# A change to a kernel

A Trainium2 kernel in raw Bass. Each change is traced through the code before it is run; then its result is given, and at the end why.

## The inputs

From the reference program:

~~~python
D_MODEL = 1024
BATCH = 1
SEQ = 1024
DEPTH = 1
HEAD_DIM = 64
FOX_HEADS = 8
DIL_GROUPS = ((128, 1), (512, 4), (2048, 16))
DIL_HEADS_PER_GROUP = 4
DIL_HEADS = DIL_HEADS_PER_GROUP * len(DIL_GROUPS)
D_FF = 4 * D_MODEL
ROPE_THETA = 500000.0
ROPE_DIM = HEAD_DIM // 4
Q_BLOCK = 128
EPS = 1e-6
NEG_INF = -1e30
FOX_W = FOX_HEADS * HEAD_DIM
DIL_W = DIL_HEADS * HEAD_DIM
DIL_OUT_W = DIL_HEADS_PER_GROUP * HEAD_DIM
IN_SPLIT_SIZES = (FOX_W, FOX_W, FOX_W, FOX_HEADS, DIL_W, DIL_W, DIL_W, D_MODEL, D_MODEL)
D_IN = sum(IN_SPLIT_SIZES)
kernel_name = 'hybrid_fox_dilated_gated_block'
_drawn_inputs = setup_inputs
def setup_inputs(seed: int = 0) -> dict:
    key = jax.random.key(seed)
    ks = jax.random.split(key, 12)
    f32 = jnp.float32
    def nrm(k, shape, fan_in):
        return jax.random.normal(k, shape, f32) * (fan_in ** -0.5)
    return {
        'x': jax.random.normal(ks[0], (BATCH, SEQ, D_MODEL), f32),
        'norm_attn_g': 1.0 + 0.02 * jax.random.normal(ks[1], (DEPTH, D_MODEL), f32),
        'w_in': nrm(ks[2], (DEPTH, D_MODEL, D_IN), D_MODEL),
        'b_forget': 2.0 + 0.5 * jax.random.normal(ks[3], (DEPTH, FOX_HEADS), f32),
        'w_branch_a': nrm(ks[4], (DEPTH, FOX_W, D_MODEL), FOX_W),
        'w_branch_b': nrm(ks[5], (DEPTH, DIL_OUT_W, D_MODEL), DIL_OUT_W),
        'w_out': nrm(ks[6], (DEPTH, D_MODEL, D_MODEL), D_MODEL),
        'norm_mlp_g': 1.0 + 0.02 * jax.random.normal(ks[7], (DEPTH, D_MODEL), f32),
        'w_up': nrm(ks[8], (DEPTH, D_MODEL, D_FF), D_MODEL),
        'w_down': nrm(ks[9], (DEPTH, D_FF, D_MODEL), D_FF),
        'norm_final_g': 1.0 + 0.02 * jax.random.normal(ks[10], (D_MODEL,), f32),
    }
def setup_inputs(seed=0):
    import zlib
    import numpy as np
    out = dict(_drawn_inputs(seed))
    spreads = {}
    factors = {'norm_attn_g': 6.822, 'norm_mlp_g': 8.932, 'norm_final_g': 8.483}
    for name, (base, spread) in spreads.items():
        noise = np.random.default_rng([zlib.crc32(name.encode()), seed]).standard_normal(out[name].shape)
        drawn = base * np.exp(spread * noise) if base else spread * noise
        out[name] = __import__('jax').numpy.asarray(drawn.astype(out[name].dtype))
    for name, factor in factors.items():
        out[name] = (out[name] * factor).astype(out[name].dtype)
    return out
~~~

## The kernel

This version passes the check below. Parts that the changes do not touch are left out, as marked.

~~~python
from contextlib import ExitStack
import concourse.bass as bass
from concourse import mybir
ALU = mybir.AluOpType
ACT = mybir.ActivationFunctionType
BF16 = mybir.dt.bfloat16
F32 = mybir.dt.float32
F32R = mybir.dt.float32r
AX_X = mybir.AxisListType.X
P = 128
D = 1024
S = 1024
KC = D // P
HD = 64
HALF = 512
# ... lines 16 to 19 left out
DILATIONS = (1, 4, 16)
# ... lines 21 to 30 left out
N_DIL = 2 * len(DILATIONS)
N_FOX = FOX_HEADS // 2
N_GATE = KC
CH0 = 1
CH_OUT = CH0 + 3 * (N_DIL + N_FOX + N_GATE)
# ... lines 36 to 61 left out
A_FORMS = [(0, 0), (0, 1), (0, 2), (1, 0), (1, 1)]
for _n in range(1, UP):
    A_FORMS += [(_n + 1, 0), (_n, 2), (_n + 1, 1)]
A_FORMS += [(UP, 2)] + [(u, b) for u in range(UP + 1, N_FORM) for b in range(3)]
A_FORM = {x: i + 1 for i, x in enumerate(A_FORMS)}
H_FORMS = [(w, k) for k in range(3) for w in ("b11", "b21", "t2")]
H_FORMS += [("b11", 3), ("t13", 0), ("t13", 1), ("t13", 2), ("b21", 3), ("t2", 3), ("t13", 3), ("t4b", 0), ("t4b", 1),
            ("t4b", 2), ("t4b", 3)]
H_FORM = {x: i + 1 for i, x in enumerate(H_FORMS)}
Y_ORDER = (4, 5, 6, 7, 0, 1, 2, 3)
D_ORDER = (P1, P6, P2, P5, P7, P4, P3)
D_FORM = {(c, j): 7 * c + i + 1 for c in range(8) for i, j in enumerate(D_ORDER)}
FINAL = [x for n in range(NB - 4, NB + 1) for x in ((n - 1, "22"), (n - 1, "12"), (n - 1, "21"), (n, "11"))
         if NB - 4 <= x[0] < NB]
def final_events(n):
    return [i for i, (q, what) in enumerate(FINAL) if n == (q if what == "11" else q + 1)]
def dn_forms(n):
    early = {UP + 2: [(1, P6)], UP + 3: [(1, P2), (1, P5)], UP + 4: [(1, P7), (1, P4), (1, P3)]}
    if n in early:
        return early[n]
    c, pos = divmod(n - UP, 4)
    c += 1 if pos else 0
    if c < 2 or c > 7:
        return []
# ... lines 86 to 92 stand in the diff
def group_out(t, s):
    return next((g for g, steps in enumerate(group_steps(t)) if s - 1 in steps[-1:]), None)
ROTATE_OPS = {3: (0,), 4: (1,), 5: (2, 3), 6: (4, 5), 7: (6, 7), 9: (8,), 10: (9,), 11: (10, 11),
              12: (12, 13), 13: (14, 15)}
def dil_of(t):
    return DILATIONS[t // 2] if t < N_DIL else None
def query_tile(s):
    return 2 * (s // 4) + s % 2
def head_of(s):
    return s // 2 % 2
def block_keys(B):
    t, b = divmod(B, BLOCKS)
    keys = [[j for j, _ in key_tiles(t, b // 2 * 2 + e)] for e in range(2)]
    both = [j for j in keys[0] if j in keys[1]]
    order = [(j, (0, 1)) for j in both]
    order += [(j, (e,)) for e in range(2) for j in keys[e] if j not in both]
    return min(keys[0] + keys[1]), order
def key_tiles(t, i):
    dil = dil_of(t)
    if dil is None:
        return [(j, "causal" if j == i else None) for j in range(i + 1)]
    if dil == 16:
        return [(i, None)]
    if i % (8 // dil) == 0:
# ... lines 117 to 147 left out
def build(nc, x, g_attn, w_in, b_forget, w_branch, w_out, g_mlp, w_up, w_down, g_final, rope, f_rows, r_rows, x_mid, hidden, out):
# ... lines 149 to 155 left out
    with ExitStack() as ctx:
# ... lines 157 to 168 left out
        tmp = at("tmp", [P, 7, 1024], F32, 168)
# ... lines 170 to 208 left out
        PS = [ctx.enter_context(nc.psum_tensor(f"ps{i}", [P, 1024], F32)) for i in range(4)]
# ... lines 210 to 229 left out
        k_raw, v_raw = tmp[:, 4, :], tmp[:, 5, :]
        rope_c, rope_s = tmp[:, 0, :], tmp[:, 1, :]
# ... lines 232 to 240 left out
        def score_bias(G, n):
            t, s = divmod(G, STEPS)
# ... lines 243 to 247 left out
        stat_nat = tmp[:, 1, 0:192].rearrange("p (w x c) -> p w x c", w=2, c=4)
        neg_nat, sum_nat = (tmp[:, 1, 96 * w:96 * w + 96].rearrange("p (g c) -> p g c", g=3) for w in range(2))
        mix_e = tmp[:, 1, 192:288].rearrange("p (g c) -> p g c", g=3)
        mix_r = tmp[:, 1, 288:384].rearrange("p (g c) -> p g c", g=3)
        top = tmp[:, 1, 384:416]
        lrow = [tmp[0:8, 0, :], tmp[0:8, 1, :], tmp[0:8, 3, :]]
        inv_wide = tmp[:, 5, :]
        def stat(G, w):
            t, s = divmod(G, STEPS)
# ... lines 257 to 261 left out
        def q_raw(t):
            return tmp[:, 2 + t % 2, :]
        def probs(G):
            if G < STEPS * N_DIL:
                return tmp[:, 6, HALF + (G % 2) * 256:HALF + (G % 2 + 1) * 256]
            return tmp[:, G % 2, :]
        br_in = work[:, :].rearrange("p (s k c) -> p s k c", s=2, k=6)
        og = keep[:, 0:6144].rearrange("p (g c) -> p g c", g=3)
        ob = keep[:, 6144:8192]
        kp = keep[:, :].rearrange("p (k c) -> p k c", k=KC)
        gate0 = (tmp[:, 4, :], tmp[:, 2, :])
# ... lines 273 to 286 left out
        def h_tile(k, e):
            return kp[:, k + 4 * e, :] if (k, e) != (3, 1) else tmp[:, 2, :]
# ... lines 289 to 296 left out
        def a_block(q, what):
            if what in ("a11", "a12"):
                return a_raw_t[q % 2][0][:, ("a11", "a12").index(what), :]
            if what in ("s2", "s1"):
                return a_raw_t[q % 2][1][:, ("s2", "s1").index(what), :]
            return third_raw(q)[:, {"a21": 0, "s3": 0, "a22": 1, "s4": 2}[what], :]
        s1 = [kp[:, 0, left], kp[:, 0, right]]
# ... lines 304 to 311 left out
        def dn_tiles(n):
            pos = (n - UP) % 4
            first = pos // 2 * 4 + pos % 2
            return first, first + 2
        def dn_out(n, what):
            return kp[:, dn_tiles(n)[int(what[0]) - 1], (left, right)[int(what[1]) - 1]]
        def to_natural(g, copy, eng):
            eng.wait_ge(lt_done, g + 1)
            dst, src, dil = lrow[g], PS[g][0:8, :], DILATIONS[g]
            if dil > 1:
                dst = dst.rearrange("p (l r) -> p r l", r=dil)
                src = src.rearrange("p (r l) -> p r l", r=dil)
            copy(dst, src).then_inc(lt_out[g], 1)
# ... lines 325 to 385 left out
        spr_out = sem("spr_out")
        comb_ok = sem("comb_ok")
# ... lines 388 to 454 left out
        def _(sp):
            def load_chunk(slot, src, dst=None):
                dst = raw[slot][:, :] if dst is None else dst
                n = src.shape[1] * src.shape[2]
                sp.dma_start(dst[:, 0:n].rearrange("p (k c) -> p k c", k=src.shape[1]), src).then_inc(w_in_s[slot], 16)
# ... lines 460 to 481 left out
            sp.dma_start(tmp[:, 0:2, :], rope).then_inc(rope_in, 16)
            for c in range(2, CH_OUT):
                t, j = divmod(c - CH0, 3)
                t, j = {2: (MIX + 1, 0), 3: (MIX, 2), 4: (MIX + 1, 1)}.get(c - CH0 - 3 * MIX, (t, j))
# ... lines 486 to 489 left out
                if c == CH0 + 5:
# ... lines 491 to 498 left out
                if c == CH0 + 3 * MIX + 5:
# ... lines 500 to 502 left out
                f, rest = divmod(c - (CH0 + 3 * N_DIL + 9), 3)
                if rest == 0 and 0 <= f < N_FOX - 1:
                    spread_inverses(f)
            def xcol(n):
                m = OUT_ORDER[n]
                sp.dma_start(tmp[:, 2 + n % 2, :].rearrange("p (t c) -> p t c", t=8),
# ... lines 509 to 513 left out
            def load_a(q, what):
# ... lines 515 to 517 left out
                else:
                    c, g = divmod(q - UP, 2)
# ... lines 520 to 655 left out
            for n in range(UP + 3, NB):
                c, pos = divmod(n - UP, 4)
# ... lines 658 to 705 left out
        def _(pe):
# ... lines 707 to 749 left out
            def project(u, g, a, b):
                c = CH0 + 3 * u + g // 2
                cols = slice((g % 2) * HALF, (g % 2 + 1) * HALF)
                if a == 0:
                    after(pe, raw_out, 6 * u + g - (1 if u <= N_DIL and g else 0))
                    pe.wait_ge(w_lo, c + 1)
                for n in range(a, b):
                    k, (wp, mp) = n // 3, ((0, 0), (0, 1), (1, 0))[n % 3]
                    ins = pe.matmul(psp(u, g), wsp[c % 2][:, wp, k * P:(k + 1) * P], hspl[:, mp, k, cols],
                                    start=(n == 0), stop=(n == 23), skip_group_check=True)
                if b == 24:
                    ins.then_inc(w_used if g % 2 else half_done, 1)
            def project_part(G, part):
                t, s = divmod(G, STEPS)
                if t < MIX:
                    for g, steps in enumerate(group_steps(t)):
                        if s in steps:
                            per = 24 // len(steps)
                            a = (s - steps[0]) * per
                            project(t + 1, g, a + per * part // 3, a + per * (part + 1) // 3)
            def scores(G):
                t, s = divmod(G, STEPS)
# ... lines 772 to 775 left out
                if G == STEPS * N_DIL + 1:
                    pe.wait_ge(spr_out, 6)
# ... lines 778 to 811 left out
            def values(B):
                t, b = divmod(B, BLOCKS)
# ... lines 814 to 833 left out
            def mixer_steps(first, last):
                for G in range(first, last + 2):
# ... lines 836 to 839 left out
                    if first <= G - 1 < last:
# ... lines 841 to 845 left out
                    if G % 2 and first <= G - 3 < last:
                        if G % STEPS == 1 and first:
                            inverse_rows(G // STEPS - N_DIL - 1)
                        values((G - 3) // 2)
                    if G % STEPS == 1 and G < last:
                        value_transposes(G // STEPS)
            for g in range(6):
                project(0, g, 0, 24)
            pe.wait_ge(fz_ok, 1)
            mixer_steps(0, STEPS * N_DIL)
            project(N_DIL + 1, 0, 0, 8)
            pe.wait_ge(exp_done, STEPS * N_DIL)
            pe.wait_ge(pt_lo, STEPS * N_DIL)
            pe.wait_ge(on_done, BLOCKS * N_DIL)
            for g in range(3):
                for i in range(8):
                    ins = pe.transpose(PS[g][0:8, i * P:(i + 1) * P],
                                       dil_stat[:, 8 * g + i, :, :].rearrange("p w c -> p (w c)"), ident[:])
                ins.then_inc(lt_done, 1)
            project(N_DIL + 1, 0, 8, 16)
            for g in range(3):
                pe.wait_ge(lt_out[g], 1)
                for i in range(8):
                    ins = pe.transpose(pso[:, g * 64 + i * 8:g * 64 + i * 8 + 8], lrow[g][:, i * P:(i + 1) * P],
# ... lines 870 to 885 stand in the diff
                if n >= 2:
                    pe.wait_ge(spr_out, n - 1)
                for half in range(2):
                    cols = slice(half * HALF, (half + 1) * HALF)
                    ins = pe.matmul(PS[n % 2][:, cols], spread[0:8, pair, :], alpha_st[:, g, cols], start=True, stop=True)
                ins.then_inc(spr_done, 1)
            pe.wait_ge(spr_out, 5)
            mixer_steps(STEPS * N_DIL, STEPS * MIX)
            pe.wait_ge(exp_done, STEPS * MIX)
            pe.wait_ge(pt_lo, units_before(STEPS * MIX))
            pe.wait_ge(on_done, BLOCKS * MIX)
            def branches(c):
                split_products(PS[2], w_of(c), lambda part, k: br_in[:, part, k, :], 4)
                split_products(PS[3], lambda part, k: wsp[c % 2][:, part, (4 + k) * P:(5 + k) * P],
                               lambda part, k: br_in[:, part, 4 + k, :], 2).then_inc(w_used, 1)
            C = CH0 + 3 * MIX
            pe.wait_ge(w_lo, C + 3)
            split_products(PS[0], w_of(C + 2), h_at, KC).then_inc(w_used, 1)
            pe.wait_ge(w_lo, C + 4)
            pe.wait_ge(br_lo, 6)
            pe.wait_ge(raw_out, 6 * MIX + 4)
            branches(C + 3)
            pe.wait_ge(w_lo, C + 5)
            split_products(PS[1], w_of(C + 4), h_at, KC).then_inc(w_used, 1)
# ... lines 910 to 912 left out
            with pe.Fori(1, N_GATE // 2) as it:
                for n in range(6):
                    m, j = divmod(n, 3)
                    c = CH0 + 3 * MIX + n
# ... lines 917 to 924 left out
            def x_chunk(n):
# ... lines 926 to 930 left out
                for t in range(8):
                    ins = pe.transpose(PS[2 + n % 2][:, t * P:(t + 1) * P], tmp[:, 2 + n % 2, t * P:(t + 1) * P],
# ... lines 933 to 959 left out
            def mean_square():
                pe.wait_ge(acc_ok, KC + 1)
                pe.wait_ge(xres, KC)
                for i in range(8):
                    ins = pe.matmul(PS[2][:, i:i + 1], tmp[:, 1, i * P:(i + 1) * P], mean_w[:, 0:1], start=True, stop=True)
# ... lines 965 to 977 left out
            def product(n, j):
# ... lines 979 to 1010 left out
                first = j == P1 or j == P5 and n < UP + 4 or j == P2 and n < 2
                o = bank_b(n) if j == P2 else bank_c(n) if j == P5 else bank_e(n) if j == P3 else bank_a(n)
                ks = 2 if down else 4
                for k in range(ks):
# ... lines 1015 to 1017 left out
                    for m, (wp, mp) in enumerate(((0, 0), (0, 1), (1, 0))):
                        ins = pe.matmul(o, a_part(n, j, wp, k), b_block(n, j, mp, k), start=(first and k == 0 and m == 0),
# ... lines 1020 to 1046 left out
        def _(act):
            act.sem_inc(sig_ok, 1)
            chain = [0]
            def link(ins):
                chain[0] += 1
                ins.then_inc(achain, 1)
                act.wait_ge(achain, chain[0])
            def split_hi(c, wait=0):
                act.wait_ge(w_in_s[c % 2], 16 * (c // 2 + 1))
                after(act, w_used, c - 1)
                act.copy(wsp[c % 2][:, 0, :], raw[c % 2][:, :]).then_inc(w_hi, 1)
# ... lines 1058 to 1075 left out
            split_hi(0)
# ... lines 1077 to 1080 left out
            for c in range(4, KC):
                x_hi(0, c)
            square(6)
            square(7)
            root(1)
            split_hi(1)
            for c in range(KC):
                x_hi(1, c)
            act.wait_ge(consts, N_CONST)
            act.copy(spread[:], spread_f[:]).then_inc(spread_ok, 1)
            split_hi(2)
            act.wait_ge(fz_ok, 1)
            fz, fe = forget[:2]
            link(act.activation(fe, fz, ACT.Abs))
            link(act.activation(fe, fe, ACT.Exp, scale=-1.0))
            act.activation(fe, fe, ACT.Ln, bias=1.0).then_inc(fln_ok, 1)
            def group_wait(u, g):
                if g % 2:
                    act.wait_ge(w_used, CH0 + 3 * u + g // 2 + 1)
                else:
                    act.wait_ge(half_done, 3 * u + g // 2 + 1)
            def raw_evacuate(u, g):
                group_wait(u, g)
                if g == 0:
# ... lines 1105 to 1112 stand in the diff
                    if u < N_DIL:
                        act.wait_ge(roped, 16 * u + 16)
                half = g % 2
                if g < 4:
                    dst = (k_raw if g < 2 else q_raw(u))[:, half * HALF:(half + 1) * HALF]
                    src = psp(u, g)
                else:
                    d = dil_of(u) or 1
                    n = HALF // d
                    dst = v_raw.rearrange("p (r l) -> p r l", r=d)[:, :, half * n:(half + 1) * n]
                    src = psp(u, g).rearrange("p (l r) -> p r l", r=d)
                act.copy(dst, src).then_inc(raw_out, 1)
            def k_stack(u, h):
                act.wait_ge(raw_out, 6 * u + 2)
                if u < N_DIL:
                    act.wait_ge(roped, 16 * u + 8)
                after(act, qk_done, STEPS * (u - 1))
                row = 64 * h
                act.copy(ordered(k_st[u % 2][h][row:row + 64], u), natural(k_raw[row:row + 64], u)).then_inc(k_hi, 1)
            def query_hi(B, n):
                t, b = divmod(B, BLOCKS)
                if n == 0:
                    act.wait_ge(raw_out, 6 * t + 4)
                    if t < N_DIL:
                        act.wait_ge(roped, 16 * t + 16)
                    after(act, qk_done, 2 * B - 2)
                row = 64 * (b % 2)
                dst = row if n == 0 else 64 - row
                act.activation(pair_view(q_st(B)[dst:dst + 64, 0, :], t), pair_tokens(q_raw(t)[row:row + 64], t, b // 2),
                               ACT.Copy, scale=-QSCALE).then_inc(q_hi, 1)
            def values_hi(t):
                for bank in range(2):
                    act.wait_ge(vt_done, 2 * t + bank + 1)
                    after(act, pv_done, BLOCKS * t)
                    act.copy(v_part[0][:, 4 * bank:4 * bank + 4, :, :],
                             PS[2][:, bank * HALF:(bank + 1) * HALF].rearrange("p (t h d) -> p t h d", t=4, h=2)
                             ).then_inc(v_hi, 1)
            def exps(G):
                n = len(tiles_of(G))
                act.wait_ge(max_done, G + 1)
                after(act, tr_done, units_before(G - 1))
                act.activation(probs(G)[:, 0:n * P], psc[G % 2][:, 0:n * P], ACT.Exp,
# ... lines 1155 to 1161 stand in the diff
                    after(act, pv_done, G // 2 - 1)
                    act.copy(pt_tiles(G, 0, a, b),
                             PS[2][:, (u % 2) * HALF:(u % 2) * HALF + (b - a) * P].rearrange("p (j c) -> p j c", c=P)
                             ).then_inc(pt_hi, 1)
            def inverse_rows(f):
                act.wait_ge(pv_done, BLOCKS * (N_DIL + f + 1))
                after(act, inv_stored, 16 * f)
                act.copy(inv_rows[0:STEPS, :], inv_bank).then_inc(inv_out, 1)
            def out_part(B):
                row = 64 * (B % 2)
                act.wait_ge(pv_done, B + 1)
                after(act, on_done, B - 1)
                act.copy(o_part[row:row + 64, :], o_bank(B)[64 - row:P - row, :]).then_inc(op_done, 1)
            def mixer_steps(first, last):
                for G in range(first, last + 3):
                    t, s = divmod(G, STEPS)
                    if group_out(t, s) is not None and G < last:
                        raw_evacuate(t + 1, group_out(t, s))
                    if s == 0 and G > first:
                        raw_evacuate(t, 5 if t < MIX else 3)
                    if G % 2 == 0 and first <= G - 4 < last:
                        if s == 2 and first:
                            inverse_rows(t - N_DIL - 1)
                        out_part((G - 4) // 2)
                    if G < last:
                        exps(G)
                    if first <= G - 1 < last:
                        probs_hi(G - 1)
                    if G < last:
                        for B, n in query_ops(G):
# ... lines 1192 to 1203 stand in the diff
                            if s == 13:
                                split_hi(CH0 + 3 * t + 6)
            raw_evacuate(0, 0)
            raw_evacuate(0, 1)
            split_hi(3)
            raw_evacuate(0, 2)
            k_stack(0, 0)
            k_stack(0, 1)
            raw_evacuate(0, 3)
            split_hi(4)
            raw_evacuate(0, 4)
            query_hi(0, 0)
            query_hi(0, 1)
            raw_evacuate(0, 5)
# ... lines 1218 to 1232 stand in the diff
            for k in BR_ORDER:
                src = keep[:, k * 1024:(k + 1) * 1024] if k < 4 else ob[:, (k - 4) * 1024:(k - 3) * 1024]
                if k < 4:
                    act.wait_ge(norm_ok, k + 1)
                act.copy(br_in[:, 0, k, :], src).then_inc(br_hi, 1)
            C = CH0 + 3 * MIX
            split_hi(C + 3)
            act.wait_ge(raw_out, 6 * MIX + 4)
            for x in gate0:
                act.activation(x, x, ACT.Sigmoid).then_inc(sig_ok, 1)
            for n, gate in ((2, 0), (3, None), (4, 1), (5, None)):
                act.wait_ge(w_used, C + n + 1)
                if gate is not None:
                    act.activation(tmp[:, gate, :], PS[gate][:], ACT.Sigmoid).then_inc(sig_ok, 1)
                split_hi(C + n + 2)
            def gates(it, last):
                for n in range(6):
                    m, j = divmod(n, 3)
                    c = CH0 + 3 * MIX + n
                    if j < 2:
                        act.wait_ge(w_used, it * 6 + (c + 1))
                        act.wait_ge(mixed_ok, it * 2 + m + PRIME)
                        act.activation(tmp[:, j, :], PS[j][:], ACT.Sigmoid).then_inc(sig_ok, 1)
                    if last and n == 5:
# ... lines 1257 to 1276 left out
            def square_mid(n):
# ... lines 1278 to 1281 left out
                act.activation(tmp[:, 0, :], kp[:, m, :], ACT.Square).then_inc(sq_ok, 1)
# ... lines 1283 to 1313 left out
            def copy_s1(q):
# ... lines 1315 to 1321 left out
                act.copy(s1[q] if q < 2 else bank_b(q), bank_a(q)).then_inc(s1_ok, 1)
# ... lines 1323 to 1355 left out
            for n in range(KC):
# ... lines 1357 to 1365 left out
                if n + 2 < KC:
                    split_hi(CH_OUT + n + 2)
# ... lines 1368 to 1463 left out
        def _(dve):
# ... lines 1465 to 1467 left out
            def link(ins):
                chain[0] += 1
                ins.then_inc(dchain, 1)
                dve.wait_ge(dchain, chain[0])
            def split_lo(c, half=None):
                cols = slice(0, 1024) if half is None else slice(half * HALF, (half + 1) * HALF)
                dve.wait_ge(w_hi, c + 1)
                ins = dve.tensor_tensor(wsp[c % 2][:, 1, cols], raw[c % 2][:, cols],
                                        wsp[c % 2][:, 0, cols].bitcast(F32), ALU.subtract)
                if half != 0:
                    ins.then_inc(w_lo, 1)
            for half in range(2):
                h4 = slice(4 * half, 4 * half + 4)
                dve.wait_ge(x_sq, 4 * half + 4)
                dve.tensor_scalar(xstat[:, h4], xstat[:, h4], 1.0 / D, EPS, ALU.mult, ALU.add).then_inc(x_st, 1)
# ... lines 1483 to 1485 left out
                for i in range(4):
                    t = 4 * half + i
                    dve.tensor_scalar(x_tile(t), x_tile(t), xrstd[:, t:t + 1], None, ALU.mult).then_inc(x_scaled, 1)
                if half == 0:
                    split_lo(0)
                else:
                    split_lo(1)
                for c in range(KC):
# ... lines 1494 to 1497 left out
                    dve.scalar_tensor_tensor(out=hspl[:, 1, c, cols], in0=bank, scalar=ga_g[:, c:c + 1],
                                             in1=hspl[:, 0, c, cols].bitcast(F32), op0=ALU.mult,
# ... lines 1500 to 1505 left out
            dve.tensor_scalar(fz, PS[2][0:H8, :], bfor[0:H8, :], None, ALU.add).then_inc(fz_ok, 1)
            split_lo(2)
            link(dve.memset(fo, 1.0))
            dve.wait_ge(fln_ok, 1)
            dve.wait_ge(fz_ok, 1)
            link(dve.scalar_tensor_tensor(out=fz, in0=fz, scalar=0.0, in1=fe, op0=ALU.min, op1=ALU.subtract))
            dve.tensor_tensor_scan(fc, fo, fz, 0.0, ALU.mult, ALU.add).then_inc(fcum_ok, 1)
            dve.wait_ge(consts, N_CONST)
            def rotate(u, which, half, n):
                cols = slice(half * HALF, (half + 1) * HALF)
                x = (k_raw, q_raw(u))[which][:, cols]
                other = v_raw[:, cols]
                if n == 0:
# ... lines 1519 to 1522 left out
                    ins = dve.stream_shuffle(other, x, swap)
                else:
                    dve.wait_ge(roped, 16 * u + 8 * which + 4 * half + n)
                    if n == 1:
                        ins = dve.tensor_tensor(x, x, rope_c[:, cols], ALU.mult)
                    elif n == 2:
                        ins = dve.tensor_tensor(other, other, rope_s[:, cols], ALU.mult)
                    else:
                        ins = dve.tensor_tensor(x, x, other, ALU.add)
# ... lines 1532 to 1537 left out
            def query_lo(B, n):
                t, b = divmod(B, BLOCKS)
                row = 64 * (b % 2)
                dst = row if n == 0 else 64 - row
                dve.wait_ge(q_hi, 2 * B + n + 1)
                dve.scalar_tensor_tensor(out=pair_view(q_st(B)[dst:dst + 64, 1, :], t),
                                         in0=pair_tokens(q_raw(t)[row:row + 64], t, b // 2), scalar=-QSCALE,
                                         in1=pair_view(q_st(B)[row:row + 64, 0, :].bitcast(F32), t),
                                         op0=ALU.mult, op1=ALU.subtract).then_inc(q_lo, 1)
# ... lines 1547 to 1552 left out
                                      ALU.subtract).then_inc(v_lo, 1)
            def maxes(G):
                n = len(tiles_of(G))
                dve.wait_ge(qk_done, G + 1)
                if G >= STEPS * N_DIL and G % STEPS == 0:
                    f = G // STEPS - N_DIL
                    dve.wait_ge(fbias_in[f % 2], 32 * (f // 2 + 1))
                sc = psc[G % 2][:, 0:n * P]
                dve.tensor_tensor_reduce(sc, sc, score_bias(G, n), 1.0, FMAX, ALU.add, ALU.min,
                                         stat(G, 0)).then_inc(max_done, 1)
            def probs_lo(G):
                for n, (a, b) in enumerate(units_of(G)):
                    u = units_before(G) + n
                    dve.wait_ge(pt_hi, u + 1)
                    dve.tensor_tensor(pt_tiles(G, 1, a, b),
                                      PS[2][:, (u % 2) * HALF:(u % 2) * HALF + (b - a) * P].rearrange("p (j c) -> p j c", c=P),
                                      pt_tiles(G, 0, a, b).bitcast(F32), ALU.subtract).then_inc(pt_lo, 1)
            def inverses(f):
                dve.wait_ge(exp_done, STEPS * (N_DIL + f + 1))
                cols = slice(f * STEPS, (f + 1) * STEPS)
                dve.reciprocal(rowinv[:, cols], fox_stat[:, 1, cols]).then_inc(inv_done, 1)
            def outs(B):
                t, b = divmod(B, BLOCKS)
                row = 64 * (b % 2)
                dst = og[:, t // 2, (t % 2) * 1024:(t % 2 + 1) * 1024] if t < N_DIL else keep[:, (t - N_DIL) * 1024:(t - N_DIL + 1) * 1024]
# ... lines 1578 to 1583 stand in the diff
                o = keep[:, f * 1024:(f + 1) * 1024]
                dve.tensor_tensor(o, o, inv_wide, ALU.mult).then_inc(norm_ok, 1)
            def side_work(G):
                t, s = divmod(G, STEPS)
                u = t + 1
# ... lines 1589 to 1601 stand in the diff
                    jobs += [lambda n=n: rotate(u, n // 8, n // 4 % 2, n % 4) for n in ROTATE_OPS.get(s, ())]
                return jobs
            def mixer_steps(first, last):
                for G in range(first, last + 3):
                    t, s = divmod(G, STEPS)
                    if G % 2 == 0 and first <= G - 4 < last:
                        outs((G - 4) // 2)
                    jobs = side_work(G) if G < last else []
                    if G < last:
                        maxes(G)
                    for job in jobs[:1]:
                        job()
                    if first <= G - 1 < last:
                        probs_lo(G - 1)
                        if first and G > first and s == 0:
                            inverses(t - N_DIL - 1)
                    if G < last:
                        for B, n in query_ops(G):
                            query_lo(B, n)
                    if s == 1 and G < last:
                        values_lo(t)
                    for job in jobs[1:]:
                        job()
            for n in range(8):
                rotate(0, 0, n // 4, n % 4)
            split_lo(3)
            k_stack(0, 0)
            k_stack(0, 1)
            for n in range(8):
                rotate(0, 1, n // 4, n % 4)
            split_lo(4)
            query_lo(0, 0)
            query_lo(0, 1)
            query_lo(1, 0)
# ... lines 1636 to 1641 stand in the diff
            link(dve.tensor_tensor(top, top, neg_nat[:, 2, :], ALU.min))
            for g in range(3):
                ins = dve.tensor_tensor(mix_e[:, g, :], top, neg_nat[:, g, :], ALU.subtract)
            ins.then_inc(lsub_ok, 1)
            dve.wait_ge(lexp_ok, 1)
            link(dve.tensor_tensor(mix_r, mix_e, sum_nat, ALU.mult))
            link(dve.tensor_tensor(top, mix_r[:, 0, :], mix_r[:, 1, :], ALU.add))
            link(dve.tensor_tensor(top, top, mix_r[:, 2, :], ALU.add))
            link(dve.reciprocal(top, top))
            for g in range(3):
                ins = dve.tensor_tensor(mix_e[:, g, :], mix_e[:, g, :], top, ALU.mult)
            ins.then_inc(alpha_f, 1)
            dve.wait_ge(alpha_f, 1)
            dve.wait_ge(alpha_hi, 1)
            dve.tensor_tensor(alpha_nat[:, :, :, 1, :], mix_e.rearrange("p g (i h) -> p g i h", i=8),
                              alpha_nat[:, :, :, 0, :].bitcast(F32), ALU.subtract).then_inc(alpha_lo, 1)
            dve.wait_ge(at_done, 3)
            dve.tensor_copy(alpha_st[:, 0, :], PS[0][0:8, :]).then_inc(alpha_row[0], 1)
            dve.wait_ge(on_done, BLOCKS * N_DIL)
# ... lines 1661 to 1676 stand in the diff
                if k == N_FOX - 1:
                    normalise(k)
                dve.wait_ge(br_hi, n + 1)
                dve.tensor_tensor(br_in[:, 1, k, :], src, br_in[:, 0, k, :].bitcast(F32), ALU.subtract).then_inc(br_lo, 1)
            C = CH0 + 3 * MIX
            split_lo(C + 3)
            for n in range(2, 6):
                if n in (3, 5):
                    m = n // 4
                    pair = (gate0, (tmp[:, 0, :], tmp[:, 1, :]))[m]
                    dve.wait_ge(w_used, C + n + 1)
                    dve.wait_ge(sig_ok, 2 * m + 2 + PRIME)
                    for a in range(2):
                        dve.tensor_tensor(pair[a], pair[a], PS[2 + a][:], ALU.mult).then_inc(gmul, 1)
                    dve.wait_ge(gmul, 2 * m + 2 + PRIME)
                    dve.tensor_tensor(kp[:, m, :], pair[0], pair[1], ALU.add).then_inc(mixed_ok, 1)
                split_lo(C + n + 2)
            def mixed_lo(c):
                dve.wait_ge(m_hi, c + 1)
                dve.tensor_tensor(hspl[:, 1, c, :], kp[:, c, :], hspl[:, 0, c, :].bitcast(F32), ALU.subtract).then_inc(m_lo, 1)
            def gates(it, last):
                for n in range(6):
                    m, j = divmod(n, 3)
                    c = CH0 + 3 * MIX + n
# ... lines 1701 to 1703 left out
                    if j == 2:
                        dve.wait_ge(w_used, it * 6 + (c + 1))
                        for a in range(2):
                            dve.wait_ge(sig_ok, it * 4 + (2 * m + a + 1) + PRIME)
                            dve.tensor_tensor(tmp[:, a, :], tmp[:, a, :], PS[2 + a][:], ALU.mult).then_inc(gmul, 1)
                        dve.wait_ge(gmul, it * 4 + (2 * m + 2) + PRIME)
                        a0 = it * 2048 + m * 1024
                        dve.tensor_tensor(keep[:, a0:a0 + 1024] if last else keep[:, bass.ds(a0, 1024)], tmp[:, 0, :], tmp[:, 1, :],
                                          ALU.add).then_inc(mixed_ok, 1)
# ... lines 1713 to 1719 left out
            def add(out, a, b, op=ALU.add):
                return dve.tensor_tensor(out, a, b, op)
            def sums(q, ops=(1, 2, 3, 4)):
                a = {x: a_block(q, x) for x in ("a11", "a12", "a21", "a22", "s1", "s2", "s3", "s4")}
                for i in ops:
                    if i == 1:
# ... lines 1726 to 1730 left out
                        ins = add(a["s1"], a["a21"], a["a22"])
                    elif i == 2:
                        dve.wait_ge(a_sum, 4 * q + 1)
                        ins = add(a["s3"], a["a11"], a["a21"], ALU.subtract)
                    elif i == 3:
                        ins = add(a["s2"], a["s1"], a["a11"], ALU.subtract)
                    else:
# ... lines 1738 to 1746 left out
                        ins = add(a["s4"], a["a12"], a["s2"], ALU.subtract)
# ... lines 1748 to 1754 left out
            def h_t2a(k):
                dve.wait_ge(h_scaled, 2 * k + 2)
                add(up_t2[:, 1, k, :], h_tile(k, 1)[:, right], h_tile(k, 0)[:, right], ALU.subtract).then_inc(h_sum, 1)
            def h_t2b(k):
                dve.wait_ge(h_sum, 5 * k + 1)
                add(up_t2[:, 1, k, :], up_t2[:, 1, k, :], h_tile(k, 0)[:, left]).then_inc(h_sum, 1)
            def h_t4(k):
                dve.wait_ge(hf_lo, H_FORM["b21", k])
                dve.wait_ge(h_sum, 5 * k + 2)
                add(h_tile(k, 1)[:, left], h_tile(k, 1)[:, left], up_t2[:, 1, k, :], ALU.subtract).then_inc(h_sum, 1)
            def h_t1(k):
# ... lines 1766 to 1768 left out
                add(t[:, left], t[:, right], t[:, left], ALU.subtract).then_inc(h_sum, 1)
            def h_t3(k):
                dve.wait_ge(h_sum, 5 * k + 4)
                t = h_tile(k, 0)
                add(t[:, right], h_tile(k, 1)[:, right], t[:, right], ALU.subtract).then_inc(h_sum, 1)
            def h_lo(what, k):
# ... lines 1775 to 1782 left out
                if what in ("t13", "t4b"):
                    e = ("t13", "t4b").index(what)
                    t = up_t4b[:, :, :, k, :].rearrange("p a s c -> p s a c") if e else up_t13[k]
                    ins = add(t[:, 1, :, :], h_tile(k, e).rearrange("p (a c) -> p a c", a=2), t[:, 0, :, :].bitcast(F32),
                              ALU.subtract)
                else:
                    ins = add(out[:, 1, k, :], src, out[:, 0, k, :].bitcast(F32), ALU.subtract)
                ins.then_inc(hf_lo, 1)
            def add_square(n):
                dve.wait_ge(sq_ok, n + 1)
                dve.wait_ge(acc_ok, n + 1)
                add(tmp[:, 1, :], tmp[:, 1, :], tmp[:, 0, :]).then_inc(acc_ok, 1)
            def residual(n):
# ... lines 1796 to 1798 left out
                add(kp[:, m, :], kp[:, m, :], PS[n % 2][:]).then_inc(resid, 1)
            dve.memset(tmp[:, 1, :], 0.0).then_inc(acc_ok, 1)
            for n in range(KC - 1):
# ... lines 1802 to 1816 left out
                if n + 2 < KC:
                    split_lo(CH_OUT + n + 2)
# ... lines 1819 to 1835 left out
            dve.tensor_scalar(xstat[:], PS[2][:, 0:8], EPS, None, ALU.add).then_inc(mean_eps, 1)
# ... lines 1837 to 1841 left out
            def up_r11(q):
# ... lines 1843 to 1850 left out
                if q < 2:
                    src = u11[q]
                    dve.wait_ge(s1_ok, q + 1)
                    add(src, bank_b(q), s1[q]).then_inc(c11_ok, 1)
                    dve.wait_ge(c11_ok, q + 1)
                dve.scalar_tensor_tensor(out=u11[q % 2], in0=src, scalar=0.0, in1=rstd_l,
                                         op0=ALU.max, op1=ALU.mult).then_inc(r11_ok, 1)
            def up_c22(q):
# ... lines 1859 to 1863 left out
                add(u22[q % 2], bank_c(q), s3).then_inc(c22_ok, 1)
            def up_r22(q):
                dve.wait_ge(c22_ok, q + 1)
                dve.scalar_tensor_tensor(out=u22[q % 2], in0=u22[q % 2], scalar=0.0, in1=rstd_r,
                                         op0=ALU.max, op1=ALU.mult).then_inc(r22_ok, 1)
            def up_r21(q):
# ... lines 1870 to 1875 left out
                dve.scalar_tensor_tensor(out=u21, in0=bank_a(q), scalar=0.0, in1=rstd_l,
                                         op0=ALU.max, op1=ALU.mult).then_inc(c21_ok, 1)
            def up_c12(q):
# ... lines 1879 to 1881 left out
                add(u12, bank_c(q), s2[q % 2]).then_inc(c12_ok, 1)
            def up_r12(q):
                dve.wait_ge(c12_ok, q + 1)
                dve.scalar_tensor_tensor(out=u12, in0=u12, scalar=0.0, in1=rstd_r,
                                         op0=ALU.max, op1=ALU.mult).then_inc(r12_ok, 1)
            def t_sums(q, ops=(1, 2, 3, 4)):
                for i in ops:
                    if i == 1:
# ... lines 1890 to 1892 left out
                        ins = add(t3, u22[q % 2], u12, ALU.subtract)
                    elif i == 2:
# ... lines 1895 to 1897 left out
                        ins = add(t2, t3, u11[q % 2])
                    elif i == 3:
                        ins = add(u12, u12, u11[q % 2], ALU.subtract)
                    else:
# ... lines 1902 to 1904 left out
                        ins = add(t4, u21, t2, ALU.subtract)
                    ins.then_inc(t_ok, 1)
            def dn_lo(c, j):
                dve.wait_ge(b_hi, D_FORM[c, j])
                add(dn_b[j][:, c % 2, 1, :, :], dn_raw[j][:, c % 2, 1, :, :], dn_b[j][:, c % 2, 0, :, :].bitcast(F32),
                    ALU.subtract).then_inc(b_lo, 1)
            def dn_add(n, what):
# ... lines 1912 to 1917 left out
                add(o, o, bank(n)).then_inc(signal, 1)
            def dn_last(n, what):
# ... lines 1920 to 1925 left out
                add(o, o, bank_c(n)).then_inc(fin12 if what == "12" else fin22, 1)
            def final_sum(i):
# ... lines 1928 to 1930 left out
                if i == 0:
                    dve.wait_ge(gfin_in, 16)
                    link(dve.memset(f_acc[:], 0.0))
                else:
                    dve.wait_ge(facc, i)
                add(f_acc[:, cols], f_acc[:, cols], f_sq[:, i % 4, :]).then_inc(facc, 1)
# ... lines 1937 to 2032 left out
            for part, tiles in enumerate(((4, 5), (6, 7, 0, 1, 2, 3))):
                cols = (slice(4, 8), slice(0, 4))[part]
                dve.wait_ge(fmean, part + 1)
                dve.tensor_scalar(xstat[:, cols], ps_bank(4 + part)[:, cols], EPS, None, ALU.add).then_inc(fmean_out, 1)
# ... lines 2037 to 2039 left out
                for i in tiles:
                    n = Y_ORDER.index(i)
                    dve.wait_ge(ft_done, n + 1)
                    dve.scalar_tensor_tensor(out=y_tile[i], in0=PS[(1, 3, 0)[n % 3]][:], scalar=xrstd[:, i:i + 1],
                                             in1=f_g[:], op0=ALU.mult, op1=ALU.mult).then_inc(y_ok, 1)
# ... lines 2045 to 2083 left out
~~~

## The check

Each version is built for the chip and then run in the instruction-level simulator with its race detector on. The run must end, and the outputs must be finite and agree with the reference within bounds. A version can fail by a data race, a semaphore race, a deadlock, NaN or inf, wrong values, a read of memory that it has not written, or a refusal by the build. The simulator fills memory that was never written with NaN and refuses most reads of bytes that still belong to an earlier tile. The race detector takes semaphore waits and drains, with what follows from them, as order. Queue order serves between TensorE's matmuls and transposes, except in the row-tile case below; on another engine it does not order a compute instruction's write after an earlier compute instruction's read, whatever the distance. It also counts as data races, when nothing orders them, two engines on one PSUM bank and 32-partition quadrant, reads included; two matmuls from different row tiles of one tiling mode into one bank and quadrant; and two Pool instructions in which different Q7 cores both read or both write the same 16 partitions, the cores being counted from each operand's start partition. A wait on an engine's compute instruction covers its earlier compute instructions. Most reads of SBUF or PSUM bytes last written under another tensor's name are refused, padding included.

## Change 1, to the kernel above

~~~diff
--- before.py
+++ after.py
@@ -86,7 +86,7 @@
     return [(c, j) for j in ((P3,), (P1, P6, P2), (P5,), (P7, P4))[pos]]
 def group_steps(t):
     if t == N_DIL:
-        return (), (), (2, 3, 4, 5), (6, 7, 8, 9), (10, 11, 12), (13, 14, 15)
+        return (), (), (), (0, 1, 2), (4, 5, 6, 7, 8, 9), (10, 11, 12, 13, 14, 15)
     if t == MIX - 1:
         return (0, 1, 2, 3), (4, 5, 6, 7), (8, 9, 10, 11), (12, 13, 14, 15)
     return (0, 1, 2), (3, 4, 5), (6, 7, 8), (9, 10, 11), (12, 13), (14, 15)
@@ -870,16 +870,18 @@
                                        ident[0:8, 0:8])
             ins.then_inc(ln_done, 1)
             project(N_DIL + 1, 0, 16, 24)
+            project(N_DIL + 1, 1, 0, 12)
             pe.wait_ge(alpha_lo, 1)
             for g in range(3):
                 for i in range(8):
                     ins = pe.transpose(PS[g][0:8, i * P:(i + 1) * P],
                                        alpha_nat[:, g, i, :, :].rearrange("p s h -> p (s h)").bitcast(F32), ident[:])
                 ins.then_inc(at_done, 1)
+            project(N_DIL + 1, 1, 12, 24)
             pe.wait_ge(spread_ok, 1)
             for n in range(6):
                 g, pair = divmod(n, 2)
-                project(N_DIL + 1, 1, 4 * n, 4 * n + 4)
+                project(N_DIL + 1, 2, 4 * n, 4 * n + 4)
                 pe.wait_ge(alpha_row[g], 1)
                 if n == 1:
                     pe.wait_ge(alpha_row[1], 1)
@@ -1105,8 +1107,6 @@
                     after(act, k_lo, 2 * u)
                 elif g == 2:
                     after(act, q_lo, 2 * BLOCKS * (u - 1))
-                    if u == N_DIL + 1:
-                        act.wait_ge(comb_ok, 1)
                 elif g == 4:
                     after(act, vt_done, 2 * u)
                     after(act, norm_ok, u - 1 - N_DIL)
@@ -1155,7 +1155,7 @@
                                bias=stat(G, 0), scale=-1.0, accum_out=stat(G, 1)).then_inc(exp_done, 1)
             def probs_hi(G):
                 if G // 2 == BLOCKS * N_DIL + 1:
-                    act.wait_ge(comb_ok, 1)
+                    act.wait_ge(comb_ok, 4)
                 for n, (a, b) in enumerate(units_of(G)):
                     u = units_before(G) + n
                     act.wait_ge(tr_done, u + 1)
@@ -1192,12 +1192,12 @@
                             query_hi(B, n)
                         if s == 1:
                             values_hi(t)
-                        if s == (0 if t == N_DIL else 2):
+                        if s == 2 and t != N_DIL:
                             split_hi(CH0 + 3 * t + 4)
                         if t == MIX - 1 and s == 9:
                             split_hi(CH0 + 3 * t + 5)
                         if t + 1 < MIX:
-                            if s == 7:
+                            if s == (2 if t == N_DIL else 7):
                                 split_hi(CH0 + 3 * t + 5)
                             if s in (8, 9):
                                 k_stack(t + 1, s - 8)
@@ -1218,15 +1218,17 @@
             query_hi(1, 0)
             mixer_steps(0, STEPS * N_DIL)
             to_natural(1, lambda dst, src: act.copy(dst, src), act)
-            raw_evacuate(N_DIL + 1, 0)
+            split_hi(CH0 + 3 * N_DIL + 4)
             act.wait_ge(lsub_ok, 1)
             act.activation(mix_e, mix_e, ACT.Exp).then_inc(lexp_ok, 1)
+            raw_evacuate(N_DIL + 1, 0)
             act.wait_ge(alpha_f, 1)
             act.copy(alpha_nat[:, :, :, 0, :], mix_e.rearrange("p g (i h) -> p g i h", i=8)).then_inc(alpha_hi, 1)
             for g in (1, 2):
                 act.wait_ge(at_done, 3)
                 act.copy(alpha_st[:, g, :], PS[g][0:8, :]).then_inc(alpha_row[g], 1)
             raw_evacuate(N_DIL + 1, 1)
+            raw_evacuate(N_DIL + 1, 2)
             mixer_steps(STEPS * N_DIL, STEPS * MIX)
             act.wait_ge(pv_done, BLOCKS * MIX)
             act.wait_ge(on_done, BLOCKS * MIX)
@@ -1578,6 +1580,14 @@
                 dve.wait_ge(op_done, B + 1)
                 dve.tensor_tensor(pair_tokens(dst[row:row + 64], t, b // 2), pair_view(o_bank(B)[row:row + 64, :], t),
                                   pair_view(o_part[row:row + 64, :], t), ALU.add).then_inc(on_done, 1)
+            def merge(n):
+                g, pair = divmod(n, 2)
+                dst = ob[:, pair * 1024:(pair + 1) * 1024]
+                other = og[:, 0, pair * 1024:(pair + 1) * 1024] if g == 0 else dst
+                dve.wait_ge(spr_out, 6)
+                if g:
+                    dve.wait_ge(comb_ok, pair + 1)
+                dve.tensor_tensor(dst, other, og[:, g + 1, pair * 1024:(pair + 1) * 1024], ALU.add).then_inc(comb_ok, 1)
             def normalise(f):
                 dve.wait_ge(inv_in, 32 * (f + 1))
                 dve.wait_ge(on_done, BLOCKS * (N_DIL + f + 1))
@@ -1589,13 +1599,16 @@
                 jobs = []
                 if t == MIX - 1 and s == 10:
                     jobs += [lambda: split_lo(CH0 + 3 * t + 5, 0), lambda: split_lo(CH0 + 3 * t + 5, 1)]
-                for s0, s1, c in ((1, 1, 3 * t + 4) if t == N_DIL else (3, 4, 3 * t + 4), (8, 8, 3 * t + 5),
-                                  (14, 14, 3 * t + 6)):
+                first = t == N_DIL
+                for s0, s1, c in ((-1, -1, 3 * t + 4) if first else (3, 4, 3 * t + 4),
+                                  (3, 3, 3 * t + 5) if first else (8, 8, 3 * t + 5), (14, 14, 3 * t + 6)):
                     if u < MIX or c == 3 * t + 4:
                         jobs += [lambda c=c: split_lo(CH0 + c, 0)] if s == s0 else []
                         jobs += [lambda c=c: split_lo(CH0 + c, 1)] if s == s1 else []
                 if u < MIX and s in (9, 15):
                     jobs.append(lambda: k_stack(u, (s - 9) // 6))
+                if t == N_DIL and s in (0, 1):
+                    jobs += [lambda: merge(2 * s), lambda: merge(2 * s + 1)]
                 if t > N_DIL and s == 11:
                     jobs.append(lambda: normalise(t - N_DIL - 1))
                 if u < N_DIL:
@@ -1636,6 +1649,7 @@
             mixer_steps(0, STEPS * N_DIL)
             for g in (0, 2):
                 to_natural(g, lambda dst, src: dve.tensor_copy(dst, src), dve)
+            split_lo(CH0 + 3 * N_DIL + 4)
             dve.wait_ge(ln_done, 1)
             link(dve.tensor_copy(stat_nat, pso[:, 0:192].rearrange("p (x w c) -> p w x c", w=2, c=4)))
             link(dve.tensor_tensor(top, neg_nat[:, 0, :], neg_nat[:, 1, :], ALU.min))
@@ -1661,16 +1675,8 @@
             for n in range(6):
                 g, pair = divmod(n, 2)
                 dve.wait_ge(spr_done, n + 1)
-                dst = ob[:, pair * 1024:(pair + 1) * 1024]
-                one = dst if g == 0 else tmp[:, 3, :]
-                dve.tensor_tensor(one, PS[pair][:], og[:, g, pair * 1024:(pair + 1) * 1024], ALU.mult).then_inc(spr_out, 1)
-                if g > 0:
-                    dve.wait_ge(spr_out, n + 1)
-                    ins = dve.tensor_tensor(dst, dst, one, ALU.add)
-                    if n < 5:
-                        link(ins)
-                    else:
-                        ins.then_inc(comb_ok, 1)
+                own = og[:, g, pair * 1024:(pair + 1) * 1024]
+                dve.tensor_tensor(own, PS[pair][:], own, ALU.mult).then_inc(spr_out, 1)
             mixer_steps(STEPS * N_DIL, STEPS * MIX)
             for n, k in enumerate(BR_ORDER):
                 src = keep[:, k * 1024:(k + 1) * 1024] if k < 4 else ob[:, (k - 4) * 1024:(k - 3) * 1024]
~~~

### Trace

1. Hunks in order.
- `group_steps(6)`: groups 0 to 2 empty, group 3 (0,1,2), group 4 (4..9), group 5 (10..15).
- PE: group 1 of unit 7 goes in two halves around the alpha transposes; group 2 goes into the spread loop.
- ACT `raw_evacuate`: the `comb_ok` wait before writing `tmp[:, 3, :]` goes.
- ACT `probs_hi`: `comb_ok` 1 becomes 4.
- ACT `split_hi(23)` and `split_hi(24)` move earlier.
- ACT between mixers: `split_hi(23)` first, evacuation of group 0 after `lexp_ok`, group 2 evacuation added.
- DVE: new `merge(n)` over `og` and `ob`.
- DVE `side_work`: `split_lo(24)` at s=3, merges at s=0 and 1.
- DVE: `split_lo(23)` before the `ln_done` wait.
- DVE spread loop: products in place in `og`, sums gone.

2. Weights. Unit 7 uses chunks 22, 23, 24, 25. `split_hi(22)` and `split_lo(22)` fall at t=5, s=13 and 14. `split_hi(23)` waits `w_used` 22, met when chunk 21 (unit 6, group 5, steps 14 and 15) is done. `split_lo(23)` waits `w_hi` 24, incremented by exactly that copy. `split_hi(24)` at G=98 waits `w_used` 23, given by `project(7, 1, 12, 24)` before the loop. `split_lo(24)` at s=3 runs both halves and increments `w_lo` once, to 25. `split_hi(25)` at s=13 waits `w_used` 24, given by group 3 at s=2; `split_lo(25)` follows at 14. Each chunk is split once, in order. The -1 in the tuple suppresses only the moved job.

3. Group 0 and 1 on PE and ACT. Can the new `project(7,1,0,12)` block? At a=0 it waits `raw_out` 43. Unit 6 group 5 is evacuated at G=96 of the first ACT mixer, giving 42; `raw_evacuate(7,0)` gives 43. That one waits `half_done` 22, from `project(7,0,16,24)`, which PE issues earlier. ACT first waits `lsub_ok`, which needs `ln_done`, also earlier on PE, and `split_lo(23)`, which needs ACT's earlier `split_hi(23)`. No cycle.

4. Could group 1's bank meet DVE's read of `pso`? The definition of `psp` is left out. Yet PE starts group 1 only after `raw_out` 43, and ACT evacuates group 0 only after `lsub_ok`. That increment follows DVE's copy from `pso` through `link`. So the read is ordered before the matmul even if the banks were equal. Group 0 already stayed open across the transposes into `PS[0..2]`, and `skip_group_check=True` stands.

5. Group 2. n=0 waits `raw_out` 44 and `w_lo` 24. ACT reaches `raw_evacuate(7,1)` after `at_done` 3; it waits `w_used` CH0+21+0+1 = 23, incremented by PE before the loop. The loop gives product ranges 0..4 up to 20..24, so n=5 increments `half_done` to 23. `raw_evacuate(7,2)` waits 21+1+1 = 23. DVE's products in the loop wait only `spr_done`, so ACT waiting does not block them. `alpha_row[1]` and `[2]` are produced before ACT's group 1 evacuation.

6. Is `tmp[:, 3, :]` free without `comb_ok`? Its users were `q_raw(5)`, `lrow[2]` and the old temporary. The temporary is gone. `q_raw(5)` is covered by `q_lo` 96, and each `query_lo` waited its `q_hi`, so ACT's own reads are covered as well. `lrow[2]` is read by PE transposes issued before group 2, whose `half_done` covers them. Closed by `group_wait`.

7. Steps inside the second mixer. Group 3: per = 8, a = 0, 8, 16, with parts ending at 2, 5, 8; `raw_out` 45 is already there. It evacuates at s=3, and group 4 starts at s=4 with `raw_out` 46. Group 4: per = 4, a = 0..20, parts 1, 2, 4; evacuation at s=10 precedes group 5's start, as ACT performs it at the head of G=106 and needs only s=9. It also needs `vt_done` 14, from `value_transposes(6)` at G=97. Group 5 ends at 15 and is evacuated at G=112. Empty tuples are harmless: `steps[-1:]` is empty and `s in ()` is false. `query_hi` for unit 7 wants `raw_out` 46, reached at s=3.

8. One doubt stays. PE's first mixer runs G to 97, and t=6 now has steps 0 and 1. If `project_part` were called at G=96 there without a `G < last` guard, it would demand `raw_out` 45 and hang. Those calls are in left-out lines. The printed ACT and DVE loops guard their counterparts with `G < last`, but that does not prove PE's guard. No fault can be claimed from what is printed.

9. Spread products. `own = og[:, g, pair block]` is both output and in1, an exact overlap; in0 is PSUM, so only one tensor comes from there, which the Trainium skill's PSUM page allows. `on_done` 48 precedes the loop. PE reuses `PS[n%2]` after `spr_out` n-1, the read of n-2. Scores at G=96 follow `spr_out` 5, and at G=97 `spr_out` 6. Closed.

10. Merges. s=0: `merge(0)` writes `ob[0]` = og[0,0]+og[1,0]; `merge(1)` the same for pair 1. s=1: `merge(2)` adds og[2,0] after `comb_ok` 1; `merge(3)` adds og[2,1] after `comb_ok` 2. Three groups per pair are summed, as before. The Trainium skill's VectorE page warns that its DRAIN does not make a same-engine read after write safe; the `spr_out` 6 and `comb_ok` waits supply the order here. Both SBUF inputs start at partition 0.

11. Does the fox output overwrite `og` too early? `outs(48)` writes `keep[:, 0:1024]`, which is og[0,0], at DVE G=100, and `merge(0)` read it on the same queue; queue order does not protect that. `outs` waits `op_done` 49, from ACT's `out_part(48)` at G=100. ACT ran `probs_hi(98)` at G=99, where 98//2 = 49 = 8*6+1, so it had waited `comb_ok` 4. All four merges are complete before `out_part(48)` issues. With 1 instead of 4 this wait would cover only `merge(0)`, which is the merge that reads og[0,0]; with 4 it covers all four.

12. Can that wait hang? `merge(3)` is `jobs[1:]` at DVE G=97, behind `probs_lo(96)`, `query_lo` and `values_lo(6)`. ACT supplies `probs_hi(96)`, the queries and `values_hi(6)` at G=97, before its wait at G=99. PE's `scores(97)` needs `spr_out` 6, which precedes the DVE mixer. No cycle.

13. Late readers of `ob`: ACT's copies into `br_in` come after its `comb_ok` 4 wait, and DVE's subtract waits `br_hi`. The scratch in `tmp[:, 1, :]` is overwritten by `exps(97)` only after `max_done` 98, a later DVE instruction than the alpha subtraction. The removed `link` calls take their Python counts with them.

14. Weighing. The riskiest new access is the merges' read of `og` against the fox outputs in the same bytes; `act.wait_ge(comb_ok, 4)` followed by `op_done` closes it. The counts for chunks and groups agree throughout. The only residue is the unseen call guard of `project_part`, which would mean a hang. The forecast is that the version passes.

Verdict before the run: it passes the check (chance of passing: 82 in 100).

### Result

The version passed the check. It also gave the right result on a Trainium2 chip.

## Why change 1 passed

A near version deadlocked:

~~~text
DeadlockException: Deadlock detected!
simulate(): machine quiescent with 31 timeline(s) still parked — deadlock:
  core 0 I-11262: parked on SemWait { wait: SyncWait { sync_type: semaphore, id: 138, ant_name: Some("half_done"), wait_mode: sem_ge_imm, wait_value: Some(23), wait_reg: None }, receive_overhead_ns: 4 }
  core 0 I-14454: parked on SemWait { wait: SyncWait { sync_type: semaphore, id: 174, ant_name: Some("spr_done"), wait_mode: sem_ge_imm, wait_value: Some(1), wait_reg: None }, receive_overhead_ns: 7 }
[cut]
~~~

From that version to this one:

~~~diff
--- before.py
+++ after.py
@@ -1193,10 +1193,10 @@
                         if s == 1:
                             values_hi(t)
-                        if s == (0 if t == N_DIL else 2):
+                        if s == 2 and t != N_DIL:
                             split_hi(CH0 + 3 * t + 4)
                         if t == MIX - 1 and s == 9:
                             split_hi(CH0 + 3 * t + 5)
                         if t + 1 < MIX:
-                            if s == 7:
+                            if s == (2 if t == N_DIL else 7):
                                 split_hi(CH0 + 3 * t + 5)
                             if s in (8, 9):
@@ -1219,4 +1219,5 @@
             mixer_steps(0, STEPS * N_DIL)
             to_natural(1, lambda dst, src: act.copy(dst, src), act)
+            split_hi(CH0 + 3 * N_DIL + 4)
             act.wait_ge(lsub_ok, 1)
             act.activation(mix_e, mix_e, ACT.Exp).then_inc(lexp_ok, 1)
@@ -1599,6 +1600,7 @@
                 if t == MIX - 1 and s == 10:
                     jobs += [lambda: split_lo(CH0 + 3 * t + 5, 0), lambda: split_lo(CH0 + 3 * t + 5, 1)]
-                for s0, s1, c in ((1, 1, 3 * t + 4) if t == N_DIL else (3, 4, 3 * t + 4), (8, 8, 3 * t + 5),
-                                  (14, 14, 3 * t + 6)):
+                first = t == N_DIL
+                for s0, s1, c in ((-1, -1, 3 * t + 4) if first else (3, 4, 3 * t + 4),
+                                  (3, 3, 3 * t + 5) if first else (8, 8, 3 * t + 5), (14, 14, 3 * t + 6)):
                     if u < MIX or c == 3 * t + 4:
                         jobs += [lambda c=c: split_lo(CH0 + c, 0)] if s == s0 else []
@@ -1648,4 +1650,5 @@
             for g in (0, 2):
                 to_natural(g, lambda dst, src: dve.tensor_copy(dst, src), dve)
+            split_lo(CH0 + 3 * N_DIL + 4)
             dve.wait_ge(ln_done, 1)
             link(dve.tensor_copy(stat_nat, pso[:, 0:192].rearrange("p (x w c) -> p w x c", w=2, c=4)))
~~~

The easiest place to break is group 2 of unit 7, which now runs in the spread loop before either ACT or DVE enters its second mixer. It uses chunk 1 + 21 + 1 = 23, so `project` does `pe.wait_ge(w_lo, c + 1)`, a wait for 24, before the first spread matmul.

In the near version, `split_hi(23)` stood in ACT's mixer at G=96 and `split_lo(23)` in DVE's at G=97. Before its mixer, ACT ran `raw_evacuate(N_DIL + 1, 2)`, which waits for `half_done` 21 + 1 + 1 = 23. That increment is on group 2's last matmul. DVE waited for `spr_done` 1, which PE gives only after group 2's first four matmuls. The message prints exactly these two waits. PE waiting for `w_lo` 24 is the likely third party, since the rest is cut. The rule, from the code, is that a producer placed behind a wait on its own consumer never runs.

Here `split_hi(CH0 + 3 * N_DIL + 4)` comes before ACT's `lsub_ok` wait, and `split_lo(CH0 + 3 * N_DIL + 4)` before DVE's `ln_done` wait. ACT's copy needs `w_used` 22, which chunk 21's last use gives, so `w_lo` reaches 24 without group 2. The old in-mixer calls are removed, so chunk 23 is split once. Chunk 24 follows at s=2 and s=3, before group 4 starts at s=4.

The trace in hindsight. The forecast was right. Steps 2, 3 and 5 decided it together: chunk 23 is split before the loop, neither split depends on the loop, and group 2 needs `w_lo` 24 and gives `half_done` 23. Step 14 nevertheless named the merges as the riskiest place, where the near run shows a cycle through chunk 23.

Step 2 is false in "Unit 7 uses chunks 22, 23, 24, 25". By `CH0 + 3 * u + g // 2` it uses 22, 23 and 24; 25 is unit 8's first.

Step 8 left open the guard around `project_part`, in left-out lines; the pass shows no hang there. Step 4 did not need the left-out `psp`, because `raw_out` 43 follows DVE's read of `pso`. A weaker `comb_ok` wait, as in step 11, was not run.

To carry over. When a projection moves ahead of a mixer loop, check that both halves of its weight split on ACT and DVE are issued before any wait on those engines that depends on that projection or on work queued behind it on PE.
